# A change to a kernel

A Trainium2 kernel in raw Bass. Each change is traced through the code before it is run; then its result is given, and at the end why.

## The inputs

From the reference program:

~~~python
D_MODEL = 1024
BATCH = 1
SEQ = 512
DEPTH = 1
N_MEM = 256
XATTN_HEADS = 4
XATTN_HEAD_DIM = D_MODEL // XATTN_HEADS
D_FF = 2816
GLA_HEADS = 4
GLA_DK = 64
GLA_DV = 128
GLA_KEY_W = GLA_HEADS * GLA_DK
GLA_VAL_W = GLA_HEADS * GLA_DV
GATE_RANK = 16
GATE_TAU = 16.0
CHUNK = 64
CONV_W = 512
CONV_K = 3
D_MIX = GLA_VAL_W + CONV_W
EPS = 1e-6
IN_SPLITS = (GLA_KEY_W, GLA_KEY_W, GLA_VAL_W, GLA_VAL_W, GATE_RANK, GATE_RANK,
             CONV_W, CONV_W, CONV_W)
D_IN = sum(IN_SPLITS)
DEPTH_2 = 2
N_MIXERS = 2
N_META = 16
N_HEADS = 16
QK_NOPE_DIM = 64
QK_ROPE_DIM = 32
QK_HEAD_DIM = QK_NOPE_DIM + QK_ROPE_DIM
V_HEAD_DIM = 64
Q_LORA_RANK = 384
KV_LORA_RANK = 256
ROPE_THETA = 10000.0
Q_BLOCK = 128
POOL_WINDOWS = (2, 4, 8, 16)
N_POOL_GROUPS = len(POOL_WINDOWS)
POOL_GROUP_DIM = D_MODEL // N_POOL_GROUPS
CONV_WIDTH = 3
NORM_EPS = 1e-6
N_MLA_LAYERS = len(range(0, DEPTH_2, N_MIXERS))
N_POOL_LAYERS = DEPTH_2 - N_MLA_LAYERS
_drawn_inputs = setup_inputs
def setup_inputs(seed=0):
    out = dict(first_inputs(seed))
    for name, value in second_inputs(seed + 1).items():
        if name != "x":
            out[name + "_2"] = value
    return out
def setup_inputs(seed=0):
    import zlib
    import numpy as np
    out = dict(_drawn_inputs(seed))
    spreads = {}
    factors = {'ffn1_norm': 3.031,
     'gla_norm': 5.481,
     'conv_b': 3.444,
     'xattn_norm': 8.0,
     'mem_norm': 7.861,
     'ffn2_norm': 5.431,
     'ffn_conv_b_2': 5.291}
    for name, (base, spread) in spreads.items():
        noise = np.random.default_rng([zlib.crc32(name.encode()), seed]).standard_normal(out[name].shape)
        drawn = base * np.exp(spread * noise) if base else spread * noise
        out[name] = __import__('jax').numpy.asarray(drawn.astype(out[name].dtype))
    for name, factor in factors.items():
        out[name] = (out[name] * factor).astype(out[name].dtype)
    return out
~~~

## The kernel

This version passes the check below. Parts that the changes do not touch are left out, as marked.

~~~python
from contextlib import ExitStack
import numpy as np
import concourse.bass as bass
from concourse import mybir
F32 = mybir.dt.float32
F32R = mybir.dt.float32r
U32 = mybir.dt.uint32
ALU = mybir.AluOpType
ACT = mybir.ActivationFunctionType
AX = mybir.AxisListType
P = 128
D = 1024
KD = D // P
# ... lines 14 to 23 left out
GH, GDK, GDV, CHUNK = 4, 64, 128, 64
# ... lines 25 to 29 left out
RAW, SPLIT = 4, 2
SLOT = 8 * P
NEG = -float(2 ** 127)
C_ID, C_ONE, C_MF, C_MB, C_NEG, C_NEGM, C_DUP, C_ROPE, C_COR, C_RST = 0, 128, 256, 384, 512, 640, 656, 784, 1312, 1376
C_END = 1888
GROUP_ROWS = (
# ... lines 36 to 46 left out
def constant_tile():
# ... lines 48 to 51 left out
    c[:, C_ONE:C_ONE + P] = 1.0
# ... lines 53 to 65 left out
    for g, w in enumerate(WINDOWS):
# ... lines 67 to 70 left out
class Signal:
    def __init__(self, sem):
        self.sem = sem
        self.order = {}
        self.done = 0
    def declare(self, *keys):
        for k in keys:
            assert k not in self.order, k
            self.order[k] = len(self.order) + 1
    def at(self, key):
        return self.order[key]
    def inc(self, ins, key):
        self.done += 1
        assert self.order[key] == self.done, (key, self.done)
        ins.then_inc(self.sem, 1)
    def wait(self, eng, key):
        eng.wait_ge(self.sem, self.order[key])
class Unit:
    def __init__(self, kt, cols, src, form=None):
        self.kt, self.cols, self.src, self.form = kt, cols, src, form
        self.raw_cols = cols // P * (NOPE + ROPE) if form == "rotary" else cols
# ... lines 92 to 95 left out
def build(nc, A, out):
    ctx = ExitStack()
    with ctx:
        program(nc, ctx, A, out)
def program(nc, ctx, A, out):
    def sb(name, shape, dt=F32, scope=ctx):
        return scope.enter_context(nc.sbuf_tensor(name, shape, dt))
    def sem(name):
        return ctx.enter_context(nc.semaphore(name))
# ... lines 105 to 107 left out
    raw = sb("raw", [P, RAW, SLOT])
    w_hi = sb("w_hi", [P, SPLIT, SLOT], F32R)
    w_lo = sb("w_lo", [P, SPLIT, SLOT], F32R)
    const = sb("const", [P, C_END])
    cols = sb("cols", [P, len(GROUP_ROWS), P])
# ... lines 113 to 118 left out
    ident = const[:, C_ID:C_ID + P]
    ones = const[:, C_ONE:C_ONE + P]
    def column(name, index, tile, n=1):
        for g, group in enumerate(GROUP_ROWS):
            at = 0
            for nm, ix, rows in group:
                if nm == name and ix == index:
                    return cols[:, g, bass.ds(at + tile, n)] if not isinstance(tile, int) else cols[:, g, at + tile:at + tile + n]
                at += rows
        raise KeyError(name)
    start = ExitStack()
    rows = sb("rows", [P, len(GROUP_ROWS), P], scope=start)
    x_in = sb("x_in", [P, S1 // P, D], scope=start)
# ... lines 132 to 213 left out
    end = ExitStack()
    sb("M_place_end", [P, KD, S2], scope=end)
    out_tok = sb("out_tok", [P, S1 // P, D], scope=end)
    end.close()
    PS = [ctx.enter_context(nc.psum_tensor(f"PS{i}", [P, 2, 512], F32)) for i in range(4)]
    raw_loaded = [sem(f"raw_loaded{s}") for s in range(RAW)]
    hi_done = sem("hi_done")
    lo_done = sem("lo_done")
    unit_summed = sem("unit_summed")
    unit_read = sem("unit_read")
    x_hi = sem("x_hi")
    x_lo = sem("x_lo")
    sq_done = sem("sq_done")
    acc_done = sem("acc_done")
    norm_sum = sem("norm_sum")
    norm_ms = sem("norm_ms")
    norm_sd = sem("norm_sd")
    silu_done = sem("silu_done")
    hid_prod = sem("hid_prod")
    hid_hi = sem("hid_hi")
    hid_lo = sem("hid_lo")
    conv_tap = sem("conv_tap")
    conv_mid = sem("conv_mid")
    conv_done = sem("conv_done")
    post_scaled = sem("post_scaled")
# ... lines 239 to 244 stand in the diff
    out_done = sem("out_done")
    dve_step = sem("dve_step")
    act_step = sem("act_step")
    pool_step = sem("pool_step")
    pool_in = sem("pool_in")
    x_ready = Signal(sem("x_ready"))
    cols_ready = sem("cols_ready")
    turned = Signal(sem("turned"))
    pe_mix = Signal(sem("pe_mix"))
    act_mix = Signal(sem("act_mix"))
    dve_mix = Signal(sem("dve_mix"))
    pe_x = Signal(sem("pe_x"))
    act_x = Signal(sem("act_x"))
    dve_x = Signal(sem("dve_x"))
    pe_m = Signal(sem("pe_m"))
    job_summed = Signal(sem("job_summed"))
    job_read = Signal(sem("job_read"))
    act_m = Signal(sem("act_m"))
    dve_m = Signal(sem("dve_m"))
    out_ready = sem("out_ready")
    def tiled(w, kt, c0, width):
        return w[0:kt * P, c0:c0 + width].rearrange("(k p) m -> p k m", p=P)
    def by_tile(w, k0, kt):
        return w[k0 * P:(k0 + kt) * P, :].rearrange("(k p) (f m) -> p k f m", p=P, m=P)
    def ffn_units(wg, wu, wd, u_tile0):
        segs = []
        gv, uv = by_tile(wg, 0, KD), by_tile(wu, 0, KD)
        for f0, n in PARTS:
            body = []
            for a in range(2):
                body.append(Unit(KD, P, lambda i, f=f0 + a: gv[:, :, f + 2 * i, :]))
                body.append(Unit(KD, P, lambda i, f=f0 + a + u_tile0: uv[:, :, f + 2 * i, :]))
            segs.append(Loop(n // 2, body))
            dv = by_tile(wd, f0, n)
            segs.append(Loop(2, [Unit(n, P, lambda i, j=j, dv=dv: dv[:, :, j + 4 * i, :]) for j in range(4)]))
# ... lines 280 to 282 left out
    w_in, w_out = A["w_in"][0], A["w_out"][0]
# ... lines 284 to 293 left out
    w_kv, w_q, w_o = A["xattn_w_kv"][0], A["xattn_w_q"][0], A["xattn_w_o"][0]
# ... lines 295 to 300 left out
    w_dqkv, w_uq, w_ukv, w_mo = A["mla_w_dqkv_2"][0], A["mla_w_uq_2"][0], A["mla_w_ukv_2"][0], A["mla_w_o_2"][0]
# ... lines 302 to 310 left out
    w_pool = A["pool_w_group_2"][0]
    pool_units = [straight(w_pool[g].rearrange("(k p) m -> p k m", p=P), 2, 2 * P) for g in range(4)]
    w_cu, w_cd = A["ffn_w_up_2"], A["ffn_w_down_2"]
    SEGS = []
    PHASE = {}
    def phase(name, segs):
        PHASE[name] = sum(4 * s.count if isinstance(s, Loop) else 1 for s in SEGS)
        SEGS.extend(segs)
    phase("ffn1", ffn_units(A["ffn1_w_gate"][0], A["ffn1_w_up"][0], A["ffn1_w_down"][0], 0))
    phase("mix", mix_units)
    phase("xat", xat_units)
    phase("ffn2", ffn_units(A["ffn2_w_gate"][0], A["ffn2_w_up"][0], A["ffn2_w_down"][0], 0))
# ... lines 323 to 327 left out
    for s in SEGS:
# ... lines 329 to 331 left out
        else:
            FLAT.append(s)
    NUNITS = len(FLAT)
    def raw_view(n, u):
        return raw[:, n % RAW, 0:u.kt * u.raw_cols].rearrange("p (k m) -> p k m", k=u.kt)
    def hi_lo_pieces(n, u, dst):
        s, r = n % SPLIT, n % RAW
        if u.form == "kv":
            v = raw[:, r, 0:u.kt * u.cols].rearrange("p (g t m) -> p g t m", t=2, m=NOPE)
            half = u.kt * u.cols // 2
            cut = [slice(t * half, (t + 1) * half) for t in range(2)]
            return [(dst[:, s, c].rearrange("p (g m) -> p g m", m=NOPE), v[:, :, t, :],
                     w_hi[:, s, c].rearrange("p (g m) -> p g m", m=NOPE)) for t, c in enumerate(cut)]
        if u.form is None:
            w = u.kt * u.cols
            return [(dst[:, s, 0:w], raw[:, r, 0:w], w_hi[:, s, 0:w])]
        g = u.kt * u.cols // P
# ... lines 349 to 356 left out
    def sp_unit(sp, n, it, u):
        if n >= RAW or not (isinstance(it, int) and it == 0):
            sp.wait_ge(lo_done, later(n, it, 1 - RAW))
        sp.dma_start(raw_view(n, u), u.src(it)).then_inc(raw_loaded[n % RAW], 16)
    def walk(eng, step):
        n = 0
        for s in SEGS:
            if isinstance(s, Loop):
                for j, u in enumerate(s.units):
                    step(eng, n + j, 0, u)
                if s.count > 1:
                    with eng.Fori(1, s.count) as it:
                        for j, u in enumerate(s.units):
                            step(eng, n + j, it, u)
                n += 4 * s.count
            else:
                step(eng, n, 0, s)
                n += 1
            yield n
    def pool_unit(pool, n, it, u):
        pool.wait_ge(hi_done, later(n, it, 1))
        pieces = hi_lo_pieces(n, u, w_lo)
        for i, (d, r, h) in enumerate(pieces):
            ins = nc.gpsimd.tensor_tensor(d, r, h.bitcast(F32), ALU.subtract)
        ins.then_inc(lo_done, 1)
    def act_hi(act, n, it, u):
        act.wait_ge(raw_loaded[n % RAW], 16 * (n // RAW + 1) if isinstance(it, int) and it == 0
                    else 16 * it + 16 * (n // RAW + 1))
        if n >= SPLIT or not (isinstance(it, int) and it == 0):
            act.wait_ge(unit_summed, later(n, it, 1 - SPLIT))
        for d, r, _ in hi_lo_pieces(n, u, w_hi):
# ... lines 388 to 394 left out
    def psv(pair, blk):
        return PS[pair][:, 0, :] if blk == 1 else PS[pair][:, :, 0:CW]
# ... lines 397 to 408 left out
    def pe_unit(pe, n, it, u, ahi, alo, outs, ready=None, cols0=0, signal=True, wait=True):
# ... lines 410 to 414 left out
        for k in range(u.kt):
            if ready:
                ready(k)
            c0 = k * u.cols + cols0
# ... lines 419 to 427 left out
    def outs_of(pair, blk):
        return [(PS[pair][:, c, 0:w], c0, w) for c, c0, w in chunks(blk)]
    def pe_norm(pe, s, pair, blk, source=acc, need=None):
        if need is None:
            pe.wait_ge(acc_done, KD * s + KD)
        for ps, c, w in outs_of(pair, blk):
            ins = nc.tensor.matmul(ps, ones, source[:, c:c + w], start=True, stop=True)
        return ins
    def pe_square(pe, s, pair, blk, k):
        pe.wait_ge(sq_done, KD * s + k + 1)
        for ps, c, w in outs_of(pair, blk):
            ins = nc.tensor.matmul(ps, ones, sq[:, k % 2, c:c + w], start=(k == 0), stop=(k == KD - 1))
        ins.then_inc(acc_done, 1)
    def pe_first_unit(pe, n, s, d, blk, free):
        pair = (n + 3) % 4
        if free:
            pe.wait_ge(unit_read, free)
        def ready(k):
            if k:
                pe_square(pe, s, pair, blk, k - 1)
            pe.wait_ge(x_lo, KD * d + k + 1)
        pe_unit(pe, n, 0, FLAT[n], lambda k: hi(k, blk), lambda k: lo(k, blk), outs_of(n % 4, blk), ready)
        pe_square(pe, s, pair, blk, KD - 1)
    def step_link(eng, sm):
        n = [0]
        def link(ins):
            n[0] += 1
            ins.then_inc(sm, 1)
            eng.wait_ge(sm, n[0])
        return link
    block = ctx.enter_context(nc.Block())
# ... lines 459 to 465 stand in the diff
        if count > 2:
            with act.Fori(1, count - 1) as it:
                body(it)
        if count > 1:
            body(count - 1)
    def run_loop(eng, count, body):
        body(0)
        if count > 1:
            with eng.Fori(1, count) as it:
                body(it)
    def static(it):
        return isinstance(it, int)
    def first(it):
        return isinstance(it, int) and it == 0
    def act_split(act, d, m, j, blk, gain):
        nc.scalar.activation(hi(m, blk), xt(m, blk), ACT.Identity, scale=gain(m)).then_inc(x_hi, 1)
    def act_square(act, s, m, j, src, w):
        if not (static(m) and KD * s + m < 2):
            act.wait_ge(acc_done, m + (KD * s - 1))
        nc.scalar.activation(sq[:, j % 2, 0:w], src, ACT.Square).then_inc(sq_done, 1)
    def dve_split(dve, d, m, blk, gain):
        dve.wait_ge(x_hi, m + (KD * d + 1))
        nc.vector.scalar_tensor_tensor(lo(m, blk), xt(m, blk), gain(m), hi(m, blk).bitcast(F32), ALU.mult,
                                       ALU.subtract).then_inc(x_lo, 1)
    def dve_acc(dve, s, m, j, w):
        dve.wait_ge(sq_done, m + (KD * s + 1))
        if static(m) and m == 0:
# ... lines 493 to 503 left out
        act.wait_ge(act_step, act_steps[0])
    def act_rsqrt(act, dst, v):
        act_link(act, nc.scalar.activation(dst, v, ACT.Ln))
        return nc.scalar.activation(dst, dst, ACT.Exp, scale=-0.5)
    def newton(link, r, v, t, s, last=None):
        link(nc.vector.tensor_tensor(t, s, s, ALU.mult))
        link(nc.vector.scalar_tensor_tensor(t, t, -0.5, v, ALU.mult, ALU.mult))
        (last or link)(nc.vector.scalar_tensor_tensor(r, t, 1.5, s, ALU.add, ALU.mult))
    def dve_norm(dve, link, s, pair, blk, rc=0):
        w = width(blk)
        if s in PE_SUMMED:
            dve.wait_ge(acc_done, KD * (s + 1))
        else:
            dve.wait_ge(norm_sum, len([x for x in range(s + 1) if x not in PE_SUMMED]))
        if rc:
            link(nc.vector.tensor_scalar(ms[:, w:w + rc], PS[pair][:, 1, 0:rc], 1.0 / D, EPS, ALU.mult, ALU.add))
        nc.vector.tensor_scalar(sv(ms[:, 0:w], blk), psv(pair, blk), 1.0 / D, EPS, ALU.mult, ALU.add).then_inc(norm_ms, 1)
        dve.wait_ge(norm_sd, s + 1)
        w += rc
        newton(link, rn[:, 0:w], ms[:, 0:w], rt[:, 0:w], sd[:, 0:w])
    def gain_of(name, index):
        return lambda m: column(name, index, m)
    G_FFN1, G_MIX, G_XAT = gain_of("ffn1_norm", 0), gain_of("mix_norm", 0), gain_of("xattn_norm", 0)
    G_MEM, G_FFN2, G_FIN = gain_of("mem_norm", 0), gain_of("ffn2_norm", 0), gain_of("final_norm", None)
    G_PRE = [gain_of("norm_mix_pre_2", i) for i in range(2)]
    G_POST = [gain_of("norm_mix_post_2", i) for i in range(2)]
# ... lines 530 to 558 stand in the diff
                                      ident[0:META, 0:META])
# ... lines 560 to 581 stand in the diff
        for k in range(KD):
            turned.wait(dve, ("x", k))
            x_ready.inc(nc.vector.tensor_copy(xt(k, 1), PS[(k + 2) % 4][:, 0, :]), ("x", k))
            if k:
                dve_split(dve, D_FFN1, k - 1, 1, G_FFN1)
                dve_acc(dve, S_FFN1, k - 1, k - 1, S1)
        dve_split(dve, D_FFN1, KD - 1, 1, G_FFN1)
        dve_acc(dve, S_FFN1, KD - 1, KD - 1, S1)
    def pe_ffn(pe, name, blk, inv, s, d):
        n = PHASE[name]
        n0 = n
        for pi, (f0, nt) in enumerate(PARTS):
            def up(it, n=n, pi=pi):
                for j in range(4):
                    begin = first(it) and pi == 0
                    if begin and j == 0 and s in PE_SUMMED:
                        pe_first_unit(pe, n, s, d, blk, n)
                        continue
                    ready = None
                    if begin and j == 0:
                        ready = lambda k: pe.wait_ge(x_lo, KD * d + k + 1)
                    if begin and j == 3:
                        pe.wait_ge(norm_ms, s + 1)
                    pe_unit(pe, n + j, it, FLAT[n + j], lambda k: hi(k, blk), lambda k: lo(k, blk),
                            outs_of((n + j) % 4, blk), ready)
                    if begin and j == 0:
# ... lines 608 to 613 stand in the diff
                for j in range(4):
                    ready = None
                    if first(it) and j == 0:
                        ready = lambda k: pe.wait_ge(hid_lo, inv * FT + f0 + k + 1)
                    pe_unit(pe, n + j, it, FLAT[n + j], lambda k: h_hi[:, k, 0:width(blk)],
                            lambda k: h_lo[:, k, 0:width(blk)], outs_of((n + j) % 4, blk), ready)
            run_loop(pe, 2, down)
            n += KD
    def act_ffn(act, name, blk, inv, s, after):
        n = PHASE[name]
        w = width(blk)
        cb = (inv - 2) * FT
        for pi, (f0, nt) in enumerate(PARTS):
            count = nt // 2
            def look(it, n, j, count):
                if static(it):
                    if n + j + 2 + 4 * it < NUNITS:
                        act_hi(act, n + j + 2, it, FLAT[n + j + 2 + 4 * it])
                else:
                    act_hi(act, n + j + 2, it, FLAT[n + (j + 2) % 4])
            def up(it, n=n, pi=pi, f0=f0, count=count):
                for a in range(2):
                    g = (inv * FT + f0 + a) + 2 * it
                    look(it, n, 2 * a, count)
                    if first(it) and pi == 0 and a == 0:
                        act_sqrt(act, s, w)
# ... lines 640 to 657 left out
            def down(it, n=n, pi=pi):
                for j in range(4):
                    look(it, n, j, 2)
                    if pi == len(PARTS) - 1:
# ... lines 662 to 670 left out
    def dve_ffn(dve, link, name, blk, inv, s, after):
# ... lines 672 to 680 left out
        for pi, (f0, nt) in enumerate(PARTS):
            def up(it, n=n, f0=f0):
                for a in range(2):
                    g = (inv * FT + f0 + a) + 2 * it
                    f = (f0 + a) + 2 * it
                    for b, (buf, cv_) in enumerate(((g_buf, g_conv), (u_buf, u_conv))):
                        m = n + 2 * a + b
                        dst = buf[:, 2:2 + w] if blk == 2 else buf[:, 0:w]
                        dve.wait_ge(unit_summed, later(m, it, 1))
                        nc.vector.tensor_tensor(sv(dst, blk), psv(m % 4, blk), r, ALU.mult).then_inc(unit_read, 1)
                        if blk == 2:
                            ci = (2 * (cb + f0 + a) + b + 1) + 4 * it
                            ft = f + FT if b else f
                            dve.wait_ge(conv_tap, ci)
                            nc.vector.scalar_tensor_tensor(cv_[:, :], buf[:, 1:1 + w], tap(inv - 2, 1, ft), cv_[:, :],
                                                           ALU.mult, ALU.add).then_inc(conv_mid, 1)
                            dve.wait_ge(conv_mid, ci)
                            nc.vector.scalar_tensor_tensor(cv_[:, :], buf[:, 0:w], tap(inv - 2, 0, ft), cv_[:, :],
                                                           ALU.mult, ALU.add).then_inc(conv_done, 1)
                    up_src = u_conv if blk == 2 else u_buf
                    if blk == 2:
                        dve.wait_ge(conv_done, (2 * (cb + f0 + a) + 2) + 4 * it)
                    else:
                        dve.wait_ge(unit_read, later(n, it, 2 * a + 2))
                    dve.wait_ge(silu_done, g + 1)
                    nc.vector.tensor_tensor(hid[:, 0:w], g_act[:, 0:w], up_src[:, 0:w], ALU.mult).then_inc(hid_prod, 1)
# ... lines 707 to 712 stand in the diff
                for j in range(4):
                    m = j + 4 * it
                    dve.wait_ge(unit_summed, later(n, it, j + 1))
                    ps = psv((n + j) % 4, blk)
                    if pi:
                        dve.wait_ge(unit_read, later(n_down, it, j + 1))
                    if blk == 1:
                        nc.vector.scalar_tensor_tensor(xt(m, 1), ps, 0.5, xt(m, 1), ALU.mult, ALU.add).then_inc(unit_read, 1)
                    elif pi == 0:
                        nc.vector.tensor_copy(sv(M[:, m, :], 2), ps).then_inc(unit_read, 1)
                    else:
                        nc.vector.tensor_tensor(sv(M[:, m, :], 2), ps, sv(M[:, m, :], 2), ALU.add).then_inc(unit_read, 1)
                    if pi == len(PARTS) - 1:
                        after(m, j)
            run_loop(dve, 2, down)
            n_down = n
            n += KD
    def pe_post(pe, s, n):
        pe.wait_ge(unit_read, n)
        pe_norm(pe, s, n % 4, 2).then_inc(norm_sum, 1)
    def dve_post(dve, link, i, s, n, gain, d_next=None, g_next=None):
        dve_norm(dve, link, s, n % 4, 2)
        for k in range(KD + 2):
            if k < KD:
                if k >= 3:
                    dve.wait_ge(post_added, KD * i + k - 2)
                nc.vector.scalar_tensor_tensor(post_t[:, k % 3, 0:S2], M[:, k, :], gain(k), rn[:, 0:S2], ALU.mult,
# ... lines 740 to 753 left out
    def pe_out(pe):
        pe.wait_ge(post_added, 4 * KD)
        for t in range(S1 // P):
            for k in range(KD):
                ins = nc.tensor.transpose(PS[t][:, k // 4, (k % 4) * P:(k % 4 + 1) * P],
                                          X[:, k, META + t * P:META + (t + 1) * P], ident)
            turned.inc(ins, ("out", t))
    def dve_out(dve):
        for t in range(S1 // P):
            turned.wait(dve, ("out", t))
            nc.vector.tensor_copy(out_tok[:, t, :].rearrange("p (c w) -> p c w", c=2), PS[t][:, :, :]).then_inc(out_ready, 1)
    pe_mix.declare("lg", *[("kt", i) for i in range(4)], *[("ds", i) for i in range(4)],
                   ("att", 0), ("att", 1), ("o", 0), ("att", 2), ("o", 1), ("att", 3),
                   ("osum", 0), ("o", 2), ("osum", 1), ("o", 3), ("osum", 2), ("osum", 3))
    act_mix.declare("abs", "exp", "ln", "eq", "es", "ek", *[("r", j) for j in range(4)], *[("ktc", i) for i in range(4)],
                    *[("tap", j) for j in range(4)],
                    ("osq", 0), ("osq", 1), ("osd", 0), ("osq", 2), ("osd", 1), ("osq", 3), ("osd", 2), ("osd", 3))
    dve_mix.declare("gz", *[("min", i) for i in range(4)], "scan", "diff", ("qin", 0), ("qin", 1), ("kst", 0), ("kst", 1),
# ... lines 772 to 779 left out
    def side_of(c):
        at = c // 2
        return SIDE[2 * (c % 2) + at // 2][:, at % 2 * 256:(at % 2 + 1) * 256]
    def pe_mixer(pe):
# ... lines 784 to 823 left out
        for i in range(4):
            for t in range(4):
                ins = nc.tensor.transpose(SIDE[i][:, t * P:(t + 1) * P], t3[:, i, t * P:(t + 1) * P], ident)
# ... lines 827 to 887 left out
        for j in range(KD):
# ... lines 889 to 891 left out
            pe_unit_order(pe, m, H, L, 1, lambda at: pe.wait_ge(x_lo, KD * D_MIXO + at + 1) if j == 0 else None)
    def pe_unit_order(pe, n, ahi, alo, blk, ready):
# ... lines 894 to 897 left out
        for at, k in enumerate(MIXO_ORDER):
            ready(at)
            wh, wl = w_hi[:, s, k * P:(k + 1) * P], w_lo[:, s, k * P:(k + 1) * P]
            for ps, c, w in outs_of(n % 4, blk):
                nc.tensor.matmul(ps, wh, ahi(k)[:, c:c + w], start=(at == 0), stop=False)
                nc.tensor.matmul(ps, wh, alo(k)[:, c:c + w], start=False, stop=False)
                ins = nc.tensor.matmul(ps, wl, ahi(k)[:, c:c + w], start=False, stop=(at == u.kt - 1))
        ins.then_inc(unit_summed, 1)
    osq = [o_sq[:, h % 2, :] for h in range(4)]
    def act_mixer(act):
# ... lines 908 to 910 left out
        act.dma_start(gate_w[0:16, 0:256], A["gate_fwd_w"][0]).then_inc(small_in, 16)
        act.dma_start(gate_w[16:32, 256:512], A["gate_bwd_w"][0]).then_inc(small_in, 16)
# ... lines 913 to 978 left out
        act.dma_start(mem_in[:, :, :], A["mem"][0].rearrange("(t p) d -> p t d", p=P)).then_inc(x_loaded, 16)
# ... lines 980 to 990 left out
    def act_split_all(act, d, gain, n):
        act.wait_ge(unit_summed, n)
        for m in range(KD):
            act_split(act, d, m, m, 1, gain)
    def dve_split_all(dve, d, gain):
        for m in range(KD):
            dve_split(dve, d, m, 1, gain)
    def dve_mixer(dve, link):
# ... lines 999 to 1021 left out
        reset = const[:, C_RST:C_RST + S1]
# ... lines 1023 to 1055 left out
        def states(i):
            pe_mix.wait(dve, ("ds", i))
            order = range(0, NCH - 1) if i < 2 else range(NCH - 1, 0, -1)
            step = 1 if i < 2 else -1
            for at, c in enumerate(order):
                for a in range(2):
                    p0 = GDK * a
                    ds = side_of(c)[p0:p0 + GDK, a * GDV:(a + 1) * GDV]
                    to = state[p0:p0 + GDK, i, c + step, :]
                    if at == 0:
                        ins = nc.vector.tensor_copy(to, ds)
                    else:
                        ins = nc.vector.scalar_tensor_tensor(to, state[p0:p0 + GDK, i, c, :], dec[p0:p0 + GDK, i, c:c + 1], ds,
                                                             ALU.mult, ALU.add)
                    if at == NCH - 2 and a == 1:
# ... lines 1071 to 1103 left out
        def masked(h):
# ... lines 1105 to 1107 left out
            for d in range(2):
                mask = const[:, (C_MF, C_MB)[d]:(C_MF, C_MB)[d] + P].bitcast(U32)
# ... lines 1110 to 1140 left out
    pe_x.declare(*[("mt", k) for k in range(KD)], "msum", ("s", 0), ("s", 1),
                 *[x for i in range(16) for x in (([("s", i + 2)] if i < 14 else []) + [("t", i)]
                                                  + ([("pv", i // 4 - 1)] if i % 4 == 0 and i else []))], ("pv", 3))
    act_x.declare(*[(a, k) for k in range(KD) for a in ("mhi", "msq")], "msd", ("p", 0), ("p", 1),
                  *[x for i in range(16) for x in ((("tc", i),) if i >= 14 else (("tc", i), ("p", i + 2)))])
    dve_x.declare(*[(a, k) for k in range(KD) for a in ("mlo", "macc")], "mms", "mrn", ("max", 0),
# ... lines 1147 to 1149 left out
    def pe_xat(pe):
# ... lines 1151 to 1154 left out
        for k in range(KD):
# ... lines 1156 to 1158 left out
            for t in range(2):
                ins = nc.tensor.transpose(SIDE[k % 4][:, t * P:(t + 1) * P], mem_in[:, t, k * P:(k + 1) * P], ident)
# ... lines 1161 to 1204 left out
        def turn(i):
# ... lines 1206 to 1208 left out
            for mt in range(2):
                ins = nc.tensor.transpose(XT[:, mt * P:(mt + 1) * P], xp[:, i % 3, mt * P:(mt + 1) * P], ident)
# ... lines 1211 to 1341 left out
    def act_fin(act):
        act_sqrt(act, S_FIN, S1)
        for k in range(KD):
            x_ready.wait(act, ("fin", k))
            act_split(act, D_MLA, k, k, 2, G_PRE[0])
            act_square(act, S_MLA, k, k, X[:, k, :], S2)
    def dve_fin(dve, link):
        dve_norm(dve, link, S_FIN, (PHASE["ffn2"] + 68) % 4, 1)
        for k in range(KD + 1):
            if k < KD:
                x_ready.inc(nc.vector.scalar_tensor_tensor(xt(k, 1), xt(k, 1), G_FIN(k), rn[:, 0:S1], ALU.mult, ALU.mult),
                            ("fin", k))
            if k:
                dve_split(dve, D_MLA, k - 1, 2, G_PRE[0])
    ITEMS = (4, 2, 1, 3, 0)
    KEYS = {j: META + P * j for j in range(5)}
    QROW = {j: max(META + P * (j - 1), 0) for j in range(5)}
    TOK0 = {j: max(META + P * (j - 1), 0) for j in range(5)}
    OFF = {}
    for j in ITEMS:
        OFF[j] = sum(KEYS[i] for i in ITEMS[:ITEMS.index(j)])
    WIDE = PS[0][:, :, :].rearrange("p b c -> p (b c)")
    PLACE = {4: WIDE[:, 0:528], 2: WIDE[:, 528:800], 1: WIDE[:, 800:944], 3: PS[1][:, 0, 0:400], 0: PS[1][:, 0, 400:416]}
    GROUPS = ((4, 2, 1), (3, 0))
    SEQ = [(h, j) for h in range(MH) for j in ITEMS]
    NI = len(ITEMS)
    def group_of(j):
        return [g for g in GROUPS if j in g][0]
    class Job:
        def __init__(self, unit, kind, at, last):
            self.unit, self.kind, self.at, self.last = unit, kind, at, last
    def kv_jobs(t):
        at = [("k", (a, c)) for a in range(2) for c in range(2)] + [("v", (0, 1)), ("v", (2, 3)), ("v", (4,))]
        return [Job(3 * t, kind, (t,) + x if kind == "k" else (t, x), i == len(at) - 1) for i, (kind, x) in enumerate(at)]
# ... lines 1376 to 1385 stand in the diff
    job_read.declare(*[(j.kind, j.at) for j in JOBS if not j.last])
    JOB_BANKS = [PS[1][:, 1, :], PS[2][:, 0, :], PS[2][:, 1, :], PS[3][:, 0, :], PS[3][:, 1, :], PS[0][:, 0, :], PS[0][:, 1, :],
                 PS[1][:, 0, :]]
    def job_bank(job):
        at = JOBS.index(job)
        return JOB_BANKS[at % len(JOB_BANKS)] if at < len(FIRST_JOBS) else JOB_BANKS[0]
    def job_wait(eng, job, n, signal, unit_signal):
        if job.last:
            eng.wait_ge(unit_signal, n + job.unit + 1)
        else:
            signal.wait(eng, (job.kind, job.at))
    def pe_mla_order():
        o = [("s", 0, j) for j in ITEMS]
        for x, (h, j) in enumerate(SEQ):
            o.append(("t", h, j))
            if h + 1 < MH and j == 1:
                o += [("s", h + 1, i) for i in GROUPS[0]]
            if h + 1 < MH and j == 0:
                o += [("s", h + 1, i) for i in GROUPS[1]]
            if x:
                o.append(("pv",) + SEQ[x - 1])
        return o + [("pv",) + SEQ[-1]]
    PROBS_AT = {4: (), 2: ((0, 3), (0, 0)), 1: (), 3: ((1, 4),), 0: ((1, 2), (1, 1))}
    def act_mla_order():
        o = [("p", 0, j) for j in GROUPS[0]]
        for x, (h, j) in enumerate(SEQ):
# ... lines 1412 to 1422 left out
    def dve_mla_order():
        o = [("max", 0, j) for j in GROUPS[0]]
        for x, (h, j) in enumerate(SEQ):
            o.append(("pn", h, j))
# ... lines 1427 to 1430 left out
    pe_m.declare("sums", "dup", *pe_mla_order())
    act_m.declare(*[(a, t) for t in range(5) for a in ("chi", "csq")], "qsd", "kvsd", "krope", *act_mla_order())
    dve_m.declare(*[(a, t) for t in range(5) for a in ("clo", "cacc")], "kr", "qms", "kvms", "krope", "ct", "rkv", "masks",
# ... lines 1434 to 1442 left out
    def pe_mla(pe):
# ... lines 1444 to 1452 left out
        for pair, src in ((0, acc), (1, r_kv)):
            for ps, c, w in outs_of(pair, 2):
# ... lines 1455 to 1459 left out
        for ps, c, w in outs_of(3, 2):
            ins = nc.tensor.matmul(ps, const[NOPE:, C_DUP:C_DUP + P], q4[NOPE:, 1, c:c + w], start=True, stop=True)
# ... lines 1462 to 1464 left out
        for job in FIRST_JOBS:
            pe_job(pe, n, job)
# ... lines 1467 to 1469 left out
        for x, (h, j) in enumerate(SEQ):
# ... lines 1471 to 1486 left out
    def pe_job(pe, n, job):
        at = JOBS.index(job)
        before = at - (len(JOB_BANKS) if at < len(FIRST_JOBS) else 1)
        if before >= 0:
            job_wait(pe, JOBS[before], n, job_read, unit_read)
        m = n + job.unit
        pe.wait_ge(lo_done, m + 1)
        s, bank = m % SPLIT, job_bank(job)
        if job.kind == "v":
            for i, j in enumerate(job.at[1]):
# ... lines 1497 to 1501 left out
        else:
            _, a, c = job.at
            x_hi_, x_lo_, kt = (cq_hi, cq_lo, 3) if job.kind == "q" else (ckv_hi, ckv_lo, 2)
# ... lines 1505 to 1509 left out
        if job.last:
            ins.then_inc(unit_summed, 1)
        else:
            job_summed.inc(ins, (job.kind, job.at))
# ... lines 1514 to 1527 left out
        else:
            nc.tensor.matmul(dst, q, k, start=True, stop=False)
            w = min(P, KEYS[j])
            ins = nc.tensor.matmul(dst[:, KEYS[j] - w:], m0, m1[:, 0:w], start=False, stop=True)
        pe_m.inc(ins, ("s", h, j))
    def pe_turn(pe, x):
        h, j = SEQ[x]
        dve_m.wait(pe, ("pn", h, j))
        if x:
            act_m.wait(pe, ("tc",) + SEQ[x - 1])
        for i in range(1, j + 1):
            k0 = OFF[j] + TOK0[i]
            nc.tensor.transpose(PS[2][:, 0, (i - 1) * P:i * P], pr[:, h % 2, k0:k0 + P], ident)
        pe_m.inc(nc.tensor.transpose(PS[2][0:META, 1, 0:P], pr[:, h % 2, OFF[j]:OFF[j] + META], ident), ("t", h, j))
    def pe_values(pe, x):
        h, j = SEQ[x]
        if j == ITEMS[0] and h >= 2:
            dve_m.wait(pe, ("ol", h - 2, 1))
        act_m.wait(pe, ("tc", h, j))
        p0 = VD * (h % 2)
        nq = META if j == 0 else P
        dst = PS[3][p0:p0 + VD, 1, 0:P] if j == 4 else PS[3][p0:p0 + VD, 0, TOK0[j]:TOK0[j] + nq]
        for i in range(j + 1):
            kk = META if i == 0 else P
            ins = nc.tensor.matmul(dst, v4[0:kk, h // 4 % 2, i, h % 4 * VD:(h % 4 + 1) * VD], pt[0:kk, x % 2, i, 0:nq],
                                   start=(i == 0), stop=(i == j))
# ... lines 1554 to 1560 stand in the diff
        act_sqrt(act, S_MLA, S2)
        for t in range(5):
            hi_to(act, n + t + 2)
            act.wait_ge(unit_read, n + t + 1)
            h, _, g, _, _ = latent(t)
            act_m.inc(nc.scalar.activation(h, cq[:, t % 3, :], ACT.Identity, scale=g), ("chi", t))
            if t >= 2:
                dve_m.wait(act, ("cacc", t - 2))
            act_m.inc(nc.scalar.activation(sq[:, t % 2, 0:S2], cq[:, t % 3, :], ACT.Square), ("csq", t))
        hi_to(act, n + 7)
        dve_m.wait(act, "qms")
        act_m.inc(act_rsqrt(act, sd[:, 0:S2], ms[:, 0:S2]), "qsd")
        dve_m.wait(act, "kvms")
        act_m.inc(act_rsqrt(act, kv_sd, kv_ms), "kvsd")
        n += 6
        hi_to(act, n + 1)
        dve_m.wait(act, "krope")
        for i in range(4, 8):
            ins = nc.scalar.activation(two(k8[NOPE:, i, :]), PS[3][NOPE:, :, 0:CW], ACT.Copy)
        act_m.inc(ins, "krope")
        hi_to(act, n + 3)
        def probs(h, j):
            dve_m.wait(act, ("max", h, group_of(j)[-1]))
            if h >= 2:
                pe_m.wait(act, ("t", h - 2, j))
            act_m.inc(nc.scalar.activation(prob(h, j), PLACE[j], ACT.Exp, bias=mst[:, h, j, 0:1], accum_out=mst[:, h, j, 1:2]),
# ... lines 1587 to 1606 left out
        for x, (h, j) in enumerate(SEQ):
            t, i = x // (4 * NI), x % (4 * NI)
            if i in HI_AT:
                hi_to(act, n + min(3 * t + HI_AT[i], 3 * MH // 4 + 1))
# ... lines 1611 to 1622 left out
    def dve_mla(dve, link):
# ... lines 1624 to 1626 left out
        for t in range(5):
# ... lines 1628 to 1631 left out
            h, l, g, a, at = latent(t)
# ... lines 1633 to 1635 left out
            if at == 0:
# ... lines 1637 to 1641 left out
        rope = const[:, C_ROPE:C_ROPE + S2]
# ... lines 1643 to 1662 left out
        link(nc.vector.tensor_copy(mask_r[:, 0, :], ident))
        dve_m.inc(nc.vector.tensor_copy(mask_r[:, 1, :], const[:, C_NEG:C_NEG + P]), "masks")
        n += 6
        for job in FIRST_JOBS:
            dve_job(dve, n, job)
# ... lines 1668 to 1674 left out
        def lower(h):
            p0 = VD * (h % 2)
            for i, (c0, c1, src) in enumerate(((0, 400, PS[3][p0:p0 + VD, 0, 0:400]), (400, S2, PS[3][p0:p0 + VD, 1, 0:P]))):
# ... lines 1678 to 1682 left out
        for x, (h, j) in enumerate(SEQ):
# ... lines 1684 to 1696 left out
    def dve_job(dve, n, job):
        job_wait(dve, job, n, job_summed, unit_summed)
        bank, r = job_bank(job), []
        if job.kind == "q":
            p, a, c = job.at
            cols_ = slice(c * CW, (c + 1) * CW)
            r.append(nc.vector.tensor_tensor(q4[:, (2 * p + a) % 4, cols_], bank[:, 0:CW], ct[:, cols_], ALU.mult))
        elif job.kind == "k":
            t, a, c = job.at
            cols_ = slice(c * CW, (c + 1) * CW)
            for i in range(2):
                p0 = NOPE * i
                r.append(nc.vector.tensor_tensor(k8[0:NOPE, (4 * t + 2 * a + i) % 8, cols_], bank[p0:p0 + NOPE, 0:CW],
                                                 r_kv[p0:p0 + NOPE, cols_], ALU.mult))
        else:
            t, tiles = job.at
            for i, j in enumerate(tiles):
                rows_ = META if j == 0 else P
                r.append(nc.vector.tensor_scalar(v4[0:rows_, t % 2, j, :], bank[0:rows_, i * 256:(i + 1) * 256],
                                                 r_kv[0:rows_, S2 + j:S2 + j + 1], None, ALU.mult))
        if job.last:
            r[-1].then_inc(unit_read, 1)
        else:
            job_read.inc(r[-1], (job.kind, job.at))
    pool_mixed = Signal(sem("pool_mixed"))
    pool_evac = Signal(sem("pool_evac"))
    pool_mixed.declare(*range(4))
    pool_evac.declare(*range(0, KD, 2))
# ... lines 1725 to 1773 left out
    def window_sums(add, a, dst, win):
        src, span, turn = a, 1, 0
        while span < win:
            to, lo_ = dst[turn], 2 * span - 1
            add(to[:, :, lo_:], src[:, :, lo_:], src[:, :, lo_ - span:S2 + 16 - span])
            src, span, turn = to, 2 * span, 1 - turn
# ... lines 1780 to 1782 left out
    def pool_windows(pool):
        pool.wait_ge(pool_in, 1)
        steps = [0]
        def add(to, a, b):
# ... lines 1787 to 1789 left out
            nc.gpsimd.tensor_tensor(to, a, b, ALU.add).then_inc(pool_step, 1)
        window_sums(add, group_in(3), (pd[:, 0, :, :], pd[:, 1, :, :]), WINDOWS[3])
    def dve_pool(dve, link):
# ... lines 1793 to 1802 left out
                if mt:
                    ins.then_inc(unit_read, 1)
                else:
                    pool_evac.inc(ins, m)
        link(normed(6))
        normed(7).then_inc(pool_in, 1)
        for g, win in enumerate(WINDOWS):
            if g < 3:
                link(normed(2 * g))
                link(normed(2 * g + 1))
                src = window_sums(lambda to, a, b: link(nc.vector.tensor_tensor(to, a, b, ALU.add)), group_in(g), (pb, pc), win)
            else:
                dve.wait_ge(pool_step, 4)
                src = pd[:, 1, :, :]
            cor = const[:, C_COR + 16 * g:C_COR + 16 * (g + 1)]
            for k in range(2):
                link(nc.vector.tensor_tensor(src[:, k, 16:32], src[:, k, 16:32], cor, ALU.mult))
            pool_mixed.inc(nc.vector.scalar_tensor_tensor(mixed[:, 2 * g:2 * g + 2, :], src[:, :, 16:], 1.0 / win,
                                                          group_in(g)[:, :, 16:], ALU.mult, ALU.subtract), g)
            pool_mixed.wait(dve, g)
            for k in (2 * g, 2 * g + 1):
                dve.wait_ge(x_hi, KD * D_POOL + k + 1)
                nc.vector.tensor_tensor(lo(k, 2), mixed[:, k, :], hi(k, 2).bitcast(F32), ALU.subtract).then_inc(x_lo, 1)
            if g:
                evacuate(g - 1)
# ... lines 1828 to 1837 stand in the diff
            sp.dma_start(out[0, t * P:(t + 1) * P, :], out_tok[:, t, :]).then_inc(out_done, 16)
        sp.wait_ge(out_done, 16 * (S1 // P))
    @block.gpsimd
    def _(pool):
        after = {PHASE[name] + 1: i for i, name in enumerate(("cffn0", "pool", "cffn1"))}
        def step(pool, n, it, u):
            pool_unit(pool, n, it, u)
            if static(it) and n in after:
                pool_post(pool, after[n])
                if n == PHASE["pool"] + 1:
                    pool_windows(pool)
        for _ in walk(pool, step):
            pass
        pool_post(pool, 3)
    @block.scalar
    def _(act):
        act_start(act)
        act_ffn(act, "ffn1", 1, 0, S_FFN1, lambda m, j: (act_split(act, D_MIX, m, j, 1, G_MIX),
                                                         act_square(act, S_MIX, m, j, xt(m, 1), S1)))
        act_mixer(act)
        act_xat(act)
        act_ffn(act, "ffn2", 1, 1, S_FFN2, lambda m, j: act_square(act, S_FIN, m, j, xt(m, 1), S1))
        act_fin(act)
        act_mla(act)
        act_post(act, 0, S_MLAP, S_CF0, D_CF0, G_FPRE[0])
        act_ffn(act, "cffn0", 2, 2, S_CF0, lambda m, j: act_square(act, S_CF0P, m, j, M[:, m, :], S2))
# ... lines 1864 to 1870 left out
    def _(pe):
# ... lines 1872 to 1886 left out
    def _(dve):
        link = step_link(dve, dve_step)
        dve_start(dve)
# ... lines 1890 to 1910 left out
def kernel(**inputs):
# ... lines 1912 to 1915 left out
    for name in INPUTS + ("const",):
        a = constant_tile() if name == "const" else np.ascontiguousarray(inputs[name])
# ... lines 1918 to 1923 left out
~~~

## The check

Each version is built for the chip and then run in the instruction-level simulator with its race detector on. The run must end, and the outputs must be finite and agree with the reference within bounds. A version can fail by a data race, a semaphore race, a deadlock, NaN or inf, wrong values, a read of memory that it has not written, or a refusal by the build. The simulator fills memory that was never written with NaN and refuses most reads of bytes that still belong to an earlier tile.

## Change 1, to the kernel above

~~~diff
--- before.py
+++ after.py
@@ -239,6 +239,8 @@
     post_added = sem("post_added")
     const_in = sem("const_in")
     rows_in = sem("rows_in")
+    gain_in = sem("gain_in")
+    rest_in = sem("rest_in")
     x_loaded = sem("x_loaded")
     meta_loaded = sem("meta_loaded")
     small_in = sem("small_in")
@@ -459,7 +461,7 @@
     S_FFN1, S_MIX, S_XAT, S_FFN2, S_FIN, S_MLA, S_MLAP, S_CF0, S_CF0P, S_POOL, S_POOLP, S_CF1, S_CF1P = range(13)
     PE_SUMMED = (S_MLA, S_CF0, S_POOL, S_POOLP, S_CF1)
     D_FFN1, D_MIX, D_MIXO, D_XAT, D_XATO, D_FFN2, D_MLA, D_CF0, D_POOL, D_CF1 = range(10)
-    turned.declare("cols", "meta", *[("x", k) for k in range(KD)], *[("out", t) for t in range(4)])
+    turned.declare("gain", "meta", *[("x", k) for k in range(KD)], "cols", *[("out", t) for t in range(4)])
     x_ready.declare("meta", *[("x", k) for k in range(KD)], *[("fin", k) for k in range(KD)])
     def act_loop(act, count, body):
         body(0)
@@ -530,29 +532,34 @@
     G_FPRE = [gain_of("norm_ffn_pre_2", i) for i in range(2)]
     G_FPOST = [gain_of("norm_ffn_post_2", i) for i in range(2)]
     GROUP_SIZES = [sum(r for _, _, r in group) for group in GROUP_ROWS]
-    def act_start(act):
+    def row_loads():
+        loads = []
         for g, group in enumerate(GROUP_ROWS):
             at = 0
             for name, index, n in group:
                 v = A[name]
                 for ix in ((index,) if isinstance(index, int) else index or ()):
                     v = v[ix]
-                act.dma_start(rows[at:at + n, g, :], v.rearrange("(f p) -> f p", p=P)).then_inc(rows_in, 16)
+                loads.append((rows[at:at + n, g, :], v.rearrange("(f p) -> f p", p=P)))
                 at += n
+        return loads
+    ROW_LOADS = row_loads()
+    ACT_ROWS = 10
+    def act_start(act):
+        act.dma_start(*ROW_LOADS[0]).then_inc(gain_in, 16)
         act.dma_start(meta_in[:, :], A["meta_tokens_2"]).then_inc(meta_loaded, 16)
+        for to, v in ROW_LOADS[1:ACT_ROWS]:
+            act.dma_start(to, v).then_inc(rows_in, 16)
         hi_to(act, 1)
-        act.wait_ge(cols_ready, len(GROUP_ROWS))
+        act.wait_ge(cols_ready, 1)
         for k in range(KD):
             x_ready.wait(act, ("x", k))
             act_split(act, D_FFN1, k, k, 1, G_FFN1)
             act_square(act, S_FFN1, k, k, xt(k, 1), S1)
-    NDMA = sum(len(g) for g in GROUP_ROWS)
     def pe_start(pe):
         pe.wait_ge(const_in, 16)
-        pe.wait_ge(rows_in, 16 * NDMA)
-        for g, n in enumerate(GROUP_SIZES):
-            ins = nc.tensor.transpose(PS[0][:, g // 4, (g % 4) * P:(g % 4) * P + n], rows[0:n, g, :], ident[0:n, 0:n])
-        turned.inc(ins, "cols")
+        pe.wait_ge(gain_in, 16)
+        turned.inc(nc.tensor.transpose(PS[0][:, 1, 0:KD], rows[0:KD, 0, :], ident[0:KD, 0:KD]), "gain")
         pe.wait_ge(meta_loaded, 16)
         for k in range(KD):
             ins = nc.tensor.transpose(PS[1][:, 1, k * META:(k + 1) * META], meta_in[:, k * P:(k + 1) * P],
@@ -560,22 +567,28 @@
         turned.inc(ins, "meta")
         pe.wait_ge(x_loaded, 16 * (S1 // P))
         for k in range(KD):
-            pair = (k + 2) % 4
-            if k == 2:
-                pe.wait_ge(cols_ready, len(GROUP_ROWS))
-            if k == 3:
-                x_ready.wait(pe, "meta")
             if k >= 4:
                 x_ready.wait(pe, ("x", k - 4))
             for t in range(S1 // P):
-                ins = nc.tensor.transpose(PS[pair][:, 0, t * P:(t + 1) * P], x_in[:, t, k * P:(k + 1) * P], ident)
+                ins = nc.tensor.transpose(PS[(k + 2) % 4][:, 0, t * P:(t + 1) * P], x_in[:, t, k * P:(k + 1) * P], ident)
             turned.inc(ins, ("x", k))
         x_ready.wait(pe, ("x", KD - 1))
-    def dve_start(dve):
+    def pe_rows(pe):
+        pe.wait_ge(rest_in, 16)
+        pe.wait_ge(rows_in, 16 * (len(ROW_LOADS) - 1))
+        for g, n in enumerate(GROUP_SIZES):
+            ins = nc.tensor.transpose(PS[g // 4][:, 1, (g % 4) * P:(g % 4) * P + n], rows[0:n, g, :], ident[0:n, 0:n])
+        turned.inc(ins, "cols")
+    def dve_rows(dve):
         turned.wait(dve, "cols")
         for g, n in enumerate(GROUP_SIZES):
-            nc.vector.tensor_copy(cols[:, g, 0:n], PS[0][:, g // 4, (g % 4) * P:(g % 4) * P + n]).then_inc(cols_ready, 1)
-        dve.wait_ge(cols_ready, len(GROUP_ROWS))
+            n0 = 0 if g else KD
+            ins = nc.vector.tensor_copy(cols[:, g, n0:n], PS[g // 4][:, 1, (g % 4) * P + n0:(g % 4) * P + n])
+        ins.then_inc(cols_ready, 1)
+    def dve_start(dve):
+        turned.wait(dve, "gain")
+        nc.vector.tensor_copy(cols[:, 0, 0:KD], PS[0][:, 1, 0:KD]).then_inc(cols_ready, 1)
+        dve.wait_ge(cols_ready, 1)
         turned.wait(dve, "meta")
         x_ready.inc(nc.vector.tensor_copy(X[:, :, 0:META], PS[1][:, 1, 0:KD * META].rearrange("p (k t) -> p k t", k=KD)),
                     "meta")
@@ -608,6 +621,8 @@
                         if n:
                             pe.wait_ge(unit_read, n)
                         pe_norm(pe, s, (n + 3) % 4, blk).then_inc(norm_sum, 1)
+                if first(it) and pi == 0 and n == 0:
+                    pe_rows(pe)
             run_loop(pe, nt // 2, up)
             n += 2 * nt
             def down(it, n=n, f0=f0):
@@ -707,6 +722,8 @@
                     dve.wait_ge(hid_hi, g + 1)
                     nc.vector.tensor_tensor(h_lo[:, a + 2 * it, 0:w], hid[:, 0:w], h_hi[:, a + 2 * it, 0:w].bitcast(F32),
                                             ALU.subtract).then_inc(hid_lo, 1)
+                if first(it) and n == 0:
+                    dve_rows(dve)
             run_loop(dve, nt // 2, up)
             n += 2 * nt
             def down(it, n=n, pi=pi, n_down=n_down):
@@ -1376,10 +1393,11 @@
     def q_jobs(p):
         return [Job(3 * (p // 2) + 1 + p % 2, "q", (p, a, c), a == 1 and c == 1) for a in range(2) for c in range(2)]
     FIRST_JOBS = kv_jobs(0) + q_jobs(0)
+    JOB_TILES = (0, 1, 2, 3, 5, 6, 7, 8, 10, 11, 12, 13, 14, 15, 16)
     JOB_AT = {}
     for t in range(MH // 4):
         beside = q_jobs(2 * t + 1) + (kv_jobs(t + 1) + q_jobs(2 * t + 2) if t + 1 < MH // 4 else [])
-        for i, job in enumerate(beside):
+        for i, job in zip(JOB_TILES, beside):
             JOB_AT[4 * NI * t + i] = job
     JOBS = FIRST_JOBS + [JOB_AT[x] for x in sorted(JOB_AT)]
     job_summed.declare(*[(j.kind, j.at) for j in JOBS if not j.last])
@@ -1554,7 +1572,7 @@
         pe_m.inc(ins, ("pv", h, j))
     def prob(h, j):
         return pr[:, h % 2, OFF[j]:OFF[j] + KEYS[j]]
-    HI_AT = {6: 4, 13: 5, 17: 6}
+    HI_AT = {6: 4, 14: 5, 18: 6}
     def act_mla(act):
         n = PHASE["mla"]
         hi_to(act, n + 2)
@@ -1828,10 +1846,17 @@
         evacuate(3)
     @block.sync
     def _(sp):
-        sp.dma_start(const[:, :], A["const"]).then_inc(const_in, 16)
+        front = C_ONE + P
+        sp.dma_start(const[:, 0:front], A["const"][:, 0:front]).then_inc(const_in, 16)
         for t in range(S1 // P):
             sp.dma_start(x_in[:, t, :], A["x"][0, t * P:(t + 1) * P, :]).then_inc(x_loaded, 16)
-        for _ in walk(sp, sp_unit):
+        def step(sp, n, it, u):
+            sp_unit(sp, n, it, u)
+            if static(it) and n == RAW - 1:
+                for to, v in ROW_LOADS[ACT_ROWS:]:
+                    sp.dma_start(to, v).then_inc(rows_in, 16)
+                sp.dma_start(const[:, front:], A["const"][:, front:]).then_inc(rest_in, 16)
+        for _ in walk(sp, step):
             pass
         for t in range(S1 // P):
             sp.wait_ge(out_ready, t + 1)
~~~

### Trace

1. Hunks in order.
   - Two semaphores, `gain_in` and `rest_in`, are added.
   - `turned` is redeclared as gain, meta, x0..x7, cols, out.
   - `act_start` loads `ROW_LOADS[0]`, meta and rows 1..9, and waits for `cols_ready` 1.
   - `pe_start` transposes only the gain into `PS[0]` bank 1, and two bank waits go.
   - `pe_rows` and `dve_rows` are new; `dve_start` copies 8 columns.
   - Both rows helpers are called inside the first `up` of ffn1.
   - `JOB_TILES` respaces the MLA jobs, and `HI_AT` becomes 6, 14, 18.
   - SP splits const at column 256 and issues the remaining row loads plus the const remainder after unit 3.

2. `turned` order. PE increments gain (1), meta (2), x0..x7 (3..10), and cols (11) when `pe_rows` runs after `pe_start`. The "out" keys come last, in `pe_out`. The assertion in `inc` holds, and DVE asks in the same order.

3. PSUM at the start. Do the removed waits at k=2 and k=3 expose a bank? The x transposes write `PS[(k + 2) % 4][:, 0, ...]`: k=0 PS2, k=1 PS3, k=2 PS0, k=3 PS1, all bank 0. Gain uses PS0 bank 1, and meta uses PS1 bank 1 (128 columns). The old cols results used PS0 bank 0, which is why k=2 waited; nothing lies there now. The Trainium skill's PSUM page gives each 2 KiB bank as a separate SRAM, and `[P, 2, 512]` fp32 is two banks. k=4 returns to PS2 after `x_ready` ("x", 0), and k=7 to PS1 after ("x", 3). No bank is shared.

4. `pe_rows` banks. Group g goes to `PS[g // 4][:, 1, ...]`. The old destination `PS[0][:, g // 4]` had two banks, so at most eight groups exist and PS0 and PS1 suffice. Earlier readers of those banks were the gain and meta copies. PE has waited for ("x", 7), incremented by DVE after both. In ffn1 the block is 1, and `psv` reads `PS[pair][:, 0, :]`; the norm at pair 3 is also read there. DVE can therefore drain bank 1 while PE fills bank 0 for unit 4. The definition of `chunks` is left out, but `psv` shows where the block-1 result sits.

5. Does the inserted wait make a cycle? SP walks units 0..3 with `it` = 0 and n < RAW, so `sp_unit` skips its wait; at n=3, `static(it)` is true. It then issues the remaining rows and the rest. A symbolic trip has `static` false, so this happens once. ACT issues its nine rows before `hi_to`. PE waits for `rest_in` 16 and `rows_in` 16·(len−1), which are 9 plus len−10 loads. DVE reaches `dve_rows` after units 0..3; PE issues those units first, waiting only for `norm_ms` at j=3, which DVE supplies earlier. No instruction waits on a later one.

6. Is the rows call repeated? `n` is bound as a default: 0 in part one, `2 * nt` + KD in part two, larger in ffn2, and `first(it)` limits it to the first body. PE and DVE each run it once.

7. Semaphore values. `cols_ready` is 1 after the gain copy and 2 after the last copy of `dve_rows`; both come from DVE in order. ACT and DVE wait for 1, which only the gain copy can meet first. `rows_in` has two issuing queues, but only the full total is awaited, so no partial count is trusted. `gain_in`, `const_in` and `rest_in` have one DMA each.

8. Columns. The first copy writes `cols[:, 0, 0:8]`; `dve_rows` starts group 0 at `n0 = KD`, so the bytes ACT may be reading are not rewritten. This needs `ffn1_norm` to be the first entry of the first group, with 8 rows of 128 for 1024 values; the lines of `GROUP_ROWS` are left out.

9. Later readers of cols: nobody waits for `cols_ready` 2. Could ACT read `mix_norm` early? That read is in the last `down`. By then DVE has run `hid_prod`, `hid_lo` and `unit_read` increments behind `dve_rows` in its FIFO, and the down units depend on `hid_lo`. So the last part's results cannot exist before the copies. DVE itself waits on its own later `unit_read` in each `up`, which is later than the copies. The missing direct wait is supplied by the chain.

10. Const beyond column 256. The DVE users (`C_RST`, masks, `C_ROPE`, `C_COR`) follow `turned` "cols", which PE gives only after `rest_in`. PE's `C_DUP` follows its own wait. `ident` (0..127) and `ones` (128..255) are in the first piece, under `const_in`. The two DMAs write disjoint columns. No ACT or Pool use is printed.

11. Storage lifetime. `rows` is in the `start` scope, whose place later tensors take, and it is now read during ffn1. Does an ffn1 buffer lie on it? The allocations after `x_in` are left out. The end scope reserves `M_place_end` first, which suggests M at that base, and ffn1 with block 1 does not touch M; M has 8·528·4 = 16,896 bytes, and `rows` at most 8·512 = 4,096. That is a hint rather than proof, so the question remains as a risk.

12. MLA jobs. `beside` has 4 + 7 + 4 = 15 jobs, and `JOB_TILES` has 15 entries; the last block has 4, and `zip` stops there. Old tiles were 0..14; now q(2t+1) ends at 3, kv(t+1) runs 5..12, and q(2t+2) runs 13..16. Order stays sorted, so `job_summed` and `job_read` keep their order.

13. Is the data ready? The scores of head 4t+4 start at the j=1 tile of head 4t+3, index 17 in the block. Its q job ends at 16, one tile before those scores start. q(2t+1) ends at 3 against first need at 7. Slot reuse is safer when writes move later: q4 slots 0 and 1 were last read by scores at tiles 2 and 4.

14. `HI_AT`. hi of relative unit 4 at tile 6 needs unit 2 summed (tile 3). Unit 5 at 14 needs unit 3 (tile 12, formerly 10 for 13). Unit 6 at 18 needs unit 4 (tile 16, formerly 14 for 17). Each ACT wait targets a PE job two or more tiles back, which depends on ACT work of earlier tiles. Consumption follows: unit 4 at 13, unit 5 at 20, unit 6 at 25. At t=3 the minimum is 13, needing unit 11, summed at tile 3. The margin shrinks from 3 tiles to 2 but stays positive.

15. Weighing. No printed line yields a fault. The riskiest new access is the late `rows` read and load during ffn1; its overlay is in unseen lines. The other exposed point, cols without a wait for 2, closes with the `hid_lo` wait in the down loop. The likely outcome is a pass, with a race on the storage of `rows` as the main alternative.

Verdict before the run: it passes the check (chance of passing: 77 in 100).

### Result

The version passed the check.

## Why change 1 passed

A near version failed with a semaphore race:

~~~text
SemaphoreRace: SP (I-83) increments semaphore 124:const_in from 16 to 32 and is not ordered after PE (I-5480)'s wait for it >= 16, which can be met by SP (I-52) (incremented it to 16) and also by this update: on hardware the wait may pass after either.
~~~

From that version to this one:

~~~diff
--- before.py
+++ after.py
@@ -241,4 +241,5 @@
     rows_in = sem("rows_in")
     gain_in = sem("gain_in")
+    rest_in = sem("rest_in")
     x_loaded = sem("x_loaded")
     meta_loaded = sem("meta_loaded")
@@ -574,5 +575,5 @@
         x_ready.wait(pe, ("x", KD - 1))
     def pe_rows(pe):
-        pe.wait_ge(const_in, 32)
+        pe.wait_ge(rest_in, 16)
         pe.wait_ge(rows_in, 16 * (len(ROW_LOADS) - 1))
         for g, n in enumerate(GROUP_SIZES):
@@ -1855,5 +1856,5 @@
                 for to, v in ROW_LOADS[ACT_ROWS:]:
                     sp.dma_start(to, v).then_inc(rows_in, 16)
-                sp.dma_start(const[:, front:], A["const"][:, front:]).then_inc(const_in, 16)
+                sp.dma_start(const[:, front:], A["const"][:, front:]).then_inc(rest_in, 16)
         for _ in walk(sp, step):
             pass
~~~

The point most easily broken is the split of the `const` load. The first piece holds columns 0 to 255: `ident`, which `pe_start` reads, and `ones`, which `pe_norm` reads later; `pe_start` waits for it with `pe.wait_ge(const_in, 16)`. SP later loads the remaining columns without first waiting for that load. In this version the second DMA increments its own `rest_in`, and `pe_rows` does `pe.wait_ge(rest_in, 16)`, so 16 on `const_in` can come from the first DMA alone.

The near version let both DMAs increment `const_in`, with `pe_rows` waiting for 32. Its message names the pair: SP (I-83) takes `const_in` from 16 to 32 and is not ordered after the wait of PE (I-5480) for 16, which SP (I-52) can also meet. The wait for 32 was sound; the wait for 16 was ambiguous.

The rule stands in the message and in the Trainium skill's page on DMA: up to 16 engines add 1 each as they finish, so two DMAs in flight on one semaphore can reach 16 before the first has fully landed. PE could then transpose with an incomplete `ident`. That outcome on a chip is not run.

`rows_in` stays safe although SP and ACT both feed it: its only printed wait is for the full total, `16 * (len(ROW_LOADS) - 1)`.

The trace in hindsight. The forecast was right. Step 7 decided it: "`gain_in`, `const_in` and `rest_in` have one DMA each".

Step 5 is false in "waiting only for `norm_ms` at j=3": unit 0 also waits for `x_lo`, and `pe_norm` for `acc_done`.

Step 9 is false in "in each `up`, which is later than the copies": in the first trip the `unit_read` waits precede `dve_rows`.

Step 13 is false in "q4 slots 0 and 1 were last read by scores at tiles 2 and 4": those are head 4t+1, slot 1. Head 4t, slot 0, was scored earlier, for t above 0 at tiles 17 and 19 of the previous block.

Steps 8 and 11 rested on left-out lines (`GROUP_ROWS`, the overlay of `rows`); the pass settles both for the simulator.

To carry over. When one load is split into two DMAs and an earlier wait covers only the first, check that the second increments a different semaphore or is ordered after that wait or after the increments it counts; a larger total at the later wait does not protect the earlier one.
